# A change to a kernel

A Trainium2 kernel in raw Bass for eight cores. Each change is traced through the code before it is run; then its result is given, and at the end why.

## The inputs

From the reference program:

~~~python
D_MODEL = 1024
BATCH = 32
SEQ = 2048
DEPTH = 4
MEM_LEN = 256
POOL_WIDTH = D_MODEL // 4
POOL_GROUPS = 4
POOL_WINDOWS = (2, 4, 8, 16)
HEAD_DIM = 64
ATTN_WIDTH = 3 * D_MODEL // 8
ATTN_HEADS = ATTN_WIDTH // HEAD_DIM
DILATED_PATTERNS = ((128, 1), (512, 4), (2048, 16))
ATTN_BLOCK = 128
LRU_WIDTH = 3 * D_MODEL // 8
LRU_BLOCKS = 6
LRU_CONV = 4
LRU_C = 8.0
MIX_WIDTH = POOL_WIDTH + ATTN_WIDTH + LRU_WIDTH
IN_WIDTH = POOL_WIDTH + 3 * ATTN_WIDTH + 2 * LRU_WIDTH
MEM_HEADS = 4
MEM_HEAD_DIM = D_MODEL // MEM_HEADS
D_FF = 2816
FFN_CONV = 3
EPS = 1e-6
def setup_inputs(seed: int = 0) -> dict:
    key = jax.random.key(seed)
    ks = jax.random.split(key, 32)
    L = DEPTH
    gw = POOL_WIDTH // POOL_GROUPS
    bw = LRU_WIDTH // LRU_BLOCKS
    def nrm(k, shape, scale):
        return jax.random.normal(k, shape, jnp.float32) * scale
    a0 = jax.random.uniform(ks[14], (L, LRU_WIDTH), jnp.float32, 0.9, 0.999)
    return {
        'x': nrm(ks[0], (BATCH, SEQ, D_MODEL), 1.0),
        'mem': nrm(ks[1], (BATCH, MEM_LEN, D_MODEL), 1.0),
        'norm_mix': 1.0 + nrm(ks[2], (L, D_MODEL), 0.1),
        'w_in': nrm(ks[3], (L, D_MODEL, IN_WIDTH), D_MODEL ** -0.5),
        'pool_w': nrm(ks[4], (L, POOL_GROUPS, gw, gw), gw ** -0.5),
        'pool_scale': 1.0 + nrm(ks[5], (L, POOL_WIDTH), 0.1),
        'q_gain': 1.0 + nrm(ks[6], (L, HEAD_DIM), 0.1),
        'k_gain': 1.0 + nrm(ks[7], (L, HEAD_DIM), 0.1),
        'lru_conv_w': nrm(ks[8], (L, LRU_CONV, LRU_WIDTH), LRU_CONV ** -0.5),
        'lru_conv_b': nrm(ks[9], (L, LRU_WIDTH), 0.02),
        'lru_wa': nrm(ks[10], (L, LRU_BLOCKS, bw, bw), bw ** -0.5),
        'lru_ba': nrm(ks[11], (L, LRU_WIDTH), 0.02),
        'lru_wx': nrm(ks[12], (L, LRU_BLOCKS, bw, bw), bw ** -0.5),
        'lru_bx': nrm(ks[13], (L, LRU_WIDTH), 0.02),
        'lru_lambda': jnp.log(a0) - jnp.log1p(-a0),
        'w_out': nrm(ks[15], (L, MIX_WIDTH, D_MODEL), MIX_WIDTH ** -0.5),
        'norm_mem': 1.0 + nrm(ks[16], (L, D_MODEL), 0.1),
        'norm_memkv': 1.0 + nrm(ks[17], (L, D_MODEL), 0.1),
        'w_q_mem': nrm(ks[18], (L, D_MODEL, D_MODEL), D_MODEL ** -0.5),
        'w_kv_mem': nrm(ks[19], (L, D_MODEL, 2 * D_MODEL), D_MODEL ** -0.5),
        'mq_gain': 1.0 + nrm(ks[20], (L, MEM_HEAD_DIM), 0.1),
        'mk_gain': 1.0 + nrm(ks[21], (L, MEM_HEAD_DIM), 0.1),
        'w_o_mem': nrm(ks[22], (L, D_MODEL, D_MODEL), D_MODEL ** -0.5),
        'norm_ffn': 1.0 + nrm(ks[23], (L, D_MODEL), 0.1),
        'w_up': nrm(ks[24], (L, D_MODEL, 2 * D_FF), D_MODEL ** -0.5),
        'ffn_conv_w': nrm(ks[25], (L, FFN_CONV, D_FF), FFN_CONV ** -0.5),
        'ffn_conv_b': nrm(ks[26], (L, D_FF), 0.02),
        'w_down': nrm(ks[27], (L, D_FF, D_MODEL), D_FF ** -0.5),
    }
~~~

## The kernel

This version passes the check below. Parts that the changes do not touch are left out, as marked.

~~~python
import bisect
from contextlib import ExitStack
import numpy as np
import concourse.bass as bass
import concourse.mybir as mybir
from concourse.bass_utils import run_bass_kernel_spmd
F32 = mybir.dt.float32
BF16 = mybir.dt.bfloat16
AF = mybir.ActivationFunctionType
ALU = mybir.AluOpType
D = 1024
SEQ = 2048
DEPTH = 4
NCORE = 8
MEM = 256
DFF = 2816
NJ = DFF // 128
HJ = NJ // 2
INW = 2176
EPS = 1e-6
TT = 512
NTT = SEQ // TT
PATTERNS = ((128, 1), (512, 4), (2048, 16))
NWF = 3
NWM = 3
# ... lines 26 to 31 stand in the diff
class _Op:
    __slots__ = ("eng", "fns", "deps", "sig", "semi", "val", "dma", "dsem", "dval", "idx", "prio", "cost", "tab", "kb",
                 "nwait", "succ", "t0", "stg", "ts")
class Prog:
    ENGS = ("pe", "act", "dve", "pool", "sp")
    LAT = {"pe": 0.22, "act": 0.16, "dve": 0.12, "pool": 0.2, "sp": 0.1}
    TABLE = 1.28
    def __init__(self, nc, es):
        self.nc = nc
        self.es = es
        self.ops = []
# ... lines 43 to 46 left out
        self.rank = 0
        self.stg = ''
# ... lines 49 to 51 left out
    def op(self, eng, fns, reads=(), writes=(), dma=None, cost=0.1, tab=None, kb=0):
        o = _Op()
        o.eng = eng
        o.fns = fns if isinstance(fns, list) else [fns]
        o.sig = False
        o.dma = dma
        o.idx = len(self.ops)
        o.prio = (self.rank, o.idx)
        o.cost = cost
        o.tab = tab
        o.kb = kb
        o.stg = self.stg
# ... lines 64 to 66 left out
        for k in reads:
            w = lastw.get(k)
            if w is not None:
                deps.add(w)
            if k[0] in ("M", "F"):
                deps.update(x for x in readers.get(k, ()) if x.eng != eng)
# ... lines 73 to 83 left out
        for k in reads:
# ... lines 85 to 87 left out
            else:
                rl.append(o)
        self.ops.append(o)
# ... lines 91 to 97 left out
    def pe(self, fns, r=(), w=()):
        fl = fns if isinstance(fns, list) else [fns]
        c = 0.0
        for f in fl:
            c += max(self._free(f[1][2]), 64) / 2400.0 + 0.004
        return self.op("pe", fl, r, w, cost=c)
    def act(self, fn, r=(), w=()):
        kw = fn[2]
        c = 0.165 + self._free(kw["out"]) / 1200.0
        for k in ("scale", "bias"):
            if not isinstance(kw.get(k, 0.0), (int, float)):
                c += 0.05
        f = kw["func"]
        tab = None
        if f in (AF.Gelu_apprx_tanh, AF.Tanh):
            tab = "G"
        elif f in (AF.Exp, AF.Ln):
            tab = "E"
        return self.op("act", fn, r, w, cost=c, tab=tab)
# ... lines 117 to 125 left out
            c = 0.15 + n / 960.0
        if m == "tensor_tensor" and o.dtype == BF16 and kw["in0"].dtype == BF16 and kw["in1"].dtype == BF16:
            c = 0.15 + n / 1900.0
        return self.op("dve", fn, r, w, cost=c)
    def pool(self, fn, r=(), w=()):
# ... lines 131 to 137 stand in the diff
            o.nwait = len(o.deps)
        for o in ops:
            for d in o.deps:
                d.succ.append(o)
        ready = {e: [] for e in self.ENGS}
# ... lines 143 to 153 left out
        def make_ready(o, t):
            o.t0 = t
            lst = aready[o.tab] if o.eng == "act" else ready[o.eng]
            bisect.insort(lst, (o.prio, o), key=lambda z: z[0])
        def pick_act(t):
            cur = table[0]
            best = None
            for tb in ((None, cur) if cur is not None else (None, "G", "E")):
# ... lines 162 to 164 left out
            if cur is not None:
                other = "E" if cur == "G" else "G"
# ... lines 167 to 178 left out
            aready[best[1].tab].pop(0)
# ... lines 180 to 211 left out
        while events:
            nt, _, kind, x = events.pop()
# ... lines 214 to 231 left out
        self.ops = order
    def emit(self):
# ... lines 234 to 239 left out
        cur = {}
        for o in self.ops:
            if o.dma is not None:
                ent = self.dma_sems.get(o.dma)
                if ent is None:
                    ent = [self._new_sem("d_" + o.dma), 0]
                    self.dma_sems[o.dma] = ent
# ... lines 247 to 267 left out
        def run(engname, e):
            waited = {}
            for o in per_eng[engname]:
                need = {}
                for d in o.deps:
                    if d.dma is not None:
                        j = bisect.bisect_left(dma_idx[d.dma], o.idx) - 1
                        sem, val = d.dsem, dma_hist[d.dma][j][1]
# ... lines 276 to 280 left out
                for key, (sem, val) in need.items():
                    if waited.get(key, 0) < val:
# ... lines 283 to 293 left out
        with nc.Block() as block:
            @block.tensor
            def _(e): run("pe", e)
            @block.scalar
            def _(e): run("act", e)
            @block.vector
            def _(e): run("dve", e)
            @block.gpsimd
            def _(e): run("pool", e)
            @block.sync
            def _(e): run("sp", e)
def _piece(W, rows, cols):
    blk = np.stack([np.concatenate([W[r:r + 128, c:c + 128] for c in cols], axis=1) for r in rows], axis=1)
    return blk.reshape(128, -1)
def weight_pieces_layer(inp, l):
# ... lines 309 to 318 left out
    rows = [640, 768, 896, 0, 128, 256, 384, 512]
# ... lines 320 to 333 left out
        for oc in range(8):
            out.append(("dn%d_%d" % (part, oc), HJ, 128, _piece(w_down, drows, [oc * 128])))
    return out
class SP:
# ... lines 338 to 345 left out
    PER_LAYER = n
# ... lines 347 to 376 left out
def const_tables():
    slopes = np.array([2.0 ** (-8.0 * (h + 1) / 6) for h in range(6)], np.float64)
    j = np.arange(128)[:, None].astype(np.float64); i = np.arange(128)[None, :].astype(np.float64)
    E = np.zeros((128, 18, 2, 128), np.float64)
    for p, (w, d) in enumerate(PATTERNS):
        for h in range(6):
            S = slopes[h] * d
# ... lines 384 to 391 left out
        for hh in range(2):
# ... lines 393 to 397 left out
def build_program(nseq=4, nlayers=DEPTH, piece_meta=None):
    nc = bass.Bass("TRN2", target_bir_lowering=False)
    per_layer_elems = sum(k * n for _, k, n in piece_meta)
# ... lines 401 to 408 left out
    hD = nc.dram_tensor("hD", [nseq, D, SEQ], F32, kind="Internal").ap()
    nfD = nc.dram_tensor("nfD", [2, NTT, 128, 8 * TT], BF16, kind="Internal").ap()
    es = ExitStack()
    with es:
        P = Prog(nc, es)
        sb = lambda name, shape, dt: es.enter_context(nc.sbuf_tensor(name, shape, dt))
        hn = sb("hn", [128, 8, SEQ], BF16)
        mix = sb("mix", [128, 8, SEQ], BF16)
        kv = sb("kv", [128, 2, SEQ], BF16)
        scr = sb("scr", [128, 12, TT], F32)
        smallb = sb("smallb", [128, 7, TT], BF16)
        rsb = sb("rsb", [128, 2, TT], F32)
        sqb = sb("sqb", [128, 4, TT], BF16)
        Eb = sb("Eb", [128, 18, 256], BF16)
        hnf = sb("hnf", [128, 2, 8, TT], BF16)
        ffa = sb("ffa", [128, HJ, 2 * TT], BF16)
# ... lines 425 to 428 left out
        spt = sb("spt", [128, DEPTH, SP.PER_LAYER], F32)
        bdt = sb("bdt", [128, 8, 128], BF16)
        cst = sb("cst", [128, 34], F32)
        der = sb("der", [128, 12], F32)
        tails = sb("tails", [128, NJ, 2], F32)
        onesd = sb("onesd", [128, 128], BF16)
        onesh = sb("onesh", [128, 128], BF16)
        ones = sb("ones", [128, 128], BF16)
        bones = sb("bones", [128, 128], BF16)
        ident = sb("ident", [128, 128], BF16)
        idf = scr[:, 11, 0:128]
        memn = smallb[:, 0:4, :].rearrange("p a b -> p (a b)").rearrange("p (c m) -> p c m", c=8)
# ... lines 441 to 449 stand in the diff
        psb_ = es.enter_context(nc.psum_tensor("psb", [128, TT], F32))
        psu = es.enter_context(nc.psum_tensor("psu", [128, TT], F32))
        psv = es.enter_context(nc.psum_tensor("psv", [128, TT], F32))
        mbank = [psM[:, 0, :], psM[:, 1, :], psa[:, :], psb_[:, :]]
        fbank = [psu[:, :], psv[:, :], psG[:, 0:TT], psG[:, TT:2 * TT]]
        FK = [("F", 2), ("F", 3), ("F", 0), ("F", 1)]
        st = {"m": 0, "wf": 0, "wm": 0, "sq": 0, "hc": 0, "t1": 0, "rs": 0}
# ... lines 457 to 460 left out
        def mb():
            i = nxt("m", 4)
            return mbank[i], ("M", i)
# ... lines 464 to 466 left out
        for i, (nm, kc, n) in enumerate(piece_meta):
            index[nm] = (o_, kc, n)
            o_ += kc * n
        def weight(ring, l, nm):
            off, kc, n = index[nm]
            off += l * per_layer_elems
            if ring == "wf":
                slot = nxt("wf", NWF)
                dst = wfs[:, slot, 0:kc * n]
            else:
                slot = nxt("wm", NWM)
                dst = wms[:, slot, 0:kc * n]
            key = (ring, slot)
            P.dma(_I("dma_start", out=dst, in_=wst[:, off:off + kc * n]), "%s%d" % (ring, slot), kc * n * 128 * 2 / 1000.0,
                  w=[key], q="pool")
            return dst.rearrange("p (k n) -> p k n", k=kc), key
        P.dma(_I("dma_start", out=spt[:].rearrange("p a b -> p (a b)"), in_=spd), "c0", 300, w=["spt"])
        P.dma(_I("dma_start", out=cst[:], in_=cstd), "c1", 20, w=["cst"])
        P.dma(_I("dma_start", out=Eb[:].rearrange("p a b -> p (a b)"), in_=Ed), "c2", 1200, w=["Eb"], q="pool")
        P.dve(_I("memset", ones[:], 1.0), w=["ones"])
        P.dve(_I("memset", onesd[:], 1.0 / D), w=["onesd"])
        P.dve(_I("memset", onesh[:], 1.0 / 256.0), w=["onesh"])
        P.dve(_I("memset", bones[:], 0.0), w=["bones"])
        P.dve(_I("memset", bones[0:64, 0:64], 1.0 / 64.0), w=["bones"])
        P.dve(_I("memset", bones[64:128, 64:128], 1.0 / 64.0), w=["bones"])
        P.pool(_I("memset", idf[:], 1.0), w=[("scr", 11)])
        P.pool(_I("affine_select", out=idf[:], in_=idf[:], pattern=[[-1, 128]], compare_op=ALU.is_equal,
                  fill=0.0, base=0, channel_multiplier=1), r=[("scr", 11)], w=[("scr", 11)])
        P.dve(_I("tensor_copy", out=ident[:], in_=idf[:]), r=[("scr", 11)], w=["ident"])
# ... lines 496 to 504 stand in the diff
            P.dve(_I("tensor_tensor", out=out, in0=a, in1=b, op=op), r=r, w=w)
        def stt(out, a, s, b, r, w, op0=ALU.mult, op1=ALU.mult):
            P.dve(_I("scalar_tensor_tensor", out=out, in0=a, scalar=s, in1=b, op0=op0, op1=op1), r=r, w=w)
        def ts_(out, a, s1, s2, op0, op1, r, w):
            if op1 is None:
# ... lines 510 to 512 left out
        def S(i): return scr[:, i, :]
        def SK(i): return ("scr", i)
        def rstd(ps, pk, N):
            slot = nxt("rs", 2)
            rs = rsb[:, slot, 0:N]
            act(rs, ps[:, 0:N], AF.Ln, [pk], [("rsb", slot)], bias=EPS)
            act(rs, rs, AF.Exp, [("rsb", slot)], [("rsb", slot)], scale=-0.5)
            return rs, ("rsb", slot)
        def sumsq(srcs, keys, wmat, wkey, N):
            ps, pk = mb()
            n = len(srcs)
            for i in range(n):
                q = nxt("sq", 4)
                sq = sqb[:, q, 0:N]
                act(sq, srcs[i], AF.Square, [keys[i]] if not isinstance(keys[i], list) else keys[i], [("sqb", q)])
# ... lines 528 to 536 stand in the diff
            P.dma(_I("dma_start", out=bdt[:].rearrange("p a b -> p (a b)"), in_=bdd[:, l * 1024:(l + 1) * 1024]), "bd", 262,
                  w=["bdt"], q="pool")
            act(der[:, 0:3], spc(l, "llam", 0, 3), AF.Exp, ["spt"], ["der"], scale=-1.0)
            act(der[:, 0:3], der[:, 0:3], AF.Ln, ["der"], ["der"], bias=1.0)
            ts_(der[:, 0:3], der[:, 0:3], -4.0, None, ALU.mult, None, ["der"], ["der"])
            ts_(der[:, 3:4], spc(l, "q_gain"), 0.125, None, ALU.mult, None, ["spt", "der"], ["der"])
            ts_(der[:, 4:6], spc(l, "mqg", 0, 2), 1.0 / 16.0, None, ALU.mult, None, ["spt", "der"], ["der"])
            ts_(der[:, 6:9], spc(l, "lba", 0, 3), 0.5, None, ALU.mult, None, ["spt", "der"], ["der"])
            ts_(der[:, 9:12], spc(l, "lbx", 0, 3), 0.5, None, ALU.mult, None, ["spt", "der"], ["der"])
        def norm1(s, l):
            src = hsrc(s, l)
            for tt in range(NTT):
                ts = slice(tt * TT, (tt + 1) * TT)
                sl = [(8 * tt + c) % 12 for c in range(8)]
                for c in range(8):
                    P.dma(_I("dma_start", out=S(sl[c]), in_=src[s, c * 128:(c + 1) * 128, ts]), "nx%d" % sl[c], 262,
                          r=[("hD", s, c, tt)], w=[SK(sl[c])])
                rs, rk = sumsq([S(i) for i in sl], [SK(i) for i in sl], onesd, "onesd", TT)
                for c in range(8):
                    stt(hn[:, c, ts], S(sl[c]), spc(l, "g_mix", c), rs, [SK(sl[c]), rk, "spt"], [("hn", c, tt)])
        def qkv_units(l, c):
            w = {}
            def unit(i, tt):
# ... lines 560 to 563 left out
                wp, wk = w["qk"] if i < 2 else w["v"]
                cb = i if i < 2 else 0
                ts = slice(tt * TT, (tt + 1) * TT)
                ps, pk = mb()
                mm_group(ps, pk, [wp[:, kc, cb * 128:(cb + 1) * 128] for kc in range(8)], [hn[:, kc, ts] for kc in range(8)],
                         [wk] + hnk(tt))
                if i == 2:
                    act(kv[:, 1, ts], ps, AF.Identity, [pk], [("kv", 1, tt)])
                    return
                rs, rk = sumsq([ps], [pk], bones, "bones", TT)
                if i == 0:
                    stt(mix[:, 5 + c, ts], ps, der[:, 3:4], rs, [pk, rk, "der"], [("mix", 5 + c, tt)])
                else:
                    stt(kv[:, 0, ts], ps, spc(l, "k_gain"), rs, [pk, rk, "spt"], [("kv", 0, tt)])
            return [lambda i=i, tt=tt: unit(i, tt) for i in range(3) for tt in range(NTT)]
        def stage_lru(l, fill):
# ... lines 580 to 582 left out
            def a_unit(n):
# ... lines 584 to 587 left out
                wp, wk = wps[j]
                ts = slice(tt * TT, (tt + 1) * TT)
# ... lines 590 to 604 left out
            def b_unit(n):
                j, tt = units[n]
                ts = slice(tt * TT, (tt + 1) * TT)
# ... lines 608 to 641 left out
        def stage_pool(l):
            wp, wk = weight("wm", l, "pool")
# ... lines 644 to 650 left out
            for c in range(2):
                for tt in range(NTT):
                    ts = slice(tt * TT, (tt + 1) * TT)
# ... lines 654 to 664 left out
                pl = mix[:, 3 + c, :]
                plk = [("mix", 3 + c, tt) for tt in range(NTT)]
                for (lo, hi, F, fk) in ((0, 64, sA, AK), (64, 128, sB, BK)):
                    stt(pl[lo:hi, 16:SEQ], F[lo:hi, 16:SEQ], cst[lo:hi, 32 + c:33 + c], u[lo:hi, 16:SEQ],
                        fk + UK + ["cst"], plk, op1=ALU.subtract)
                    tt_(F[lo:hi, 0:16], F[lo:hi, 0:16], cst[lo:hi, c * 16:(c + 1) * 16], ALU.mult, fk + ["cst"], fk)
                    tt_(pl[lo:hi, 0:16], F[lo:hi, 0:16], u[lo:hi, 0:16], ALU.subtract, fk + UK, plk)
                for tt in range(NTT):
                    ts = slice(tt * TT, (tt + 1) * TT)
                    ps, pk = mb()
                    mm_group(ps, pk, [bdt[:, c, :]], [mix[:, 3 + c, ts]], ["bdt", ("mix", 3 + c, tt)])
                    act(mix[:, 3 + c, ts], ps, AF.Identity, [pk, "spt"], [("mix", 3 + c, tt)], scale=spc(l, "pool_scale", c))
        def stage_attn(c, first):
            acc = scr[:, 0:8, :].rearrange("p (a b) c -> p a (b c)", a=2)
            vt = scr[:, 8:12, :].rearrange("p a b -> p (a b)").bitcast(BF16).rearrange("p (n h k) -> p n h k", n=16, h=2)
            def VK(n): return SK(8 + n // 4)
            if first:
                P.pool(_I("memset", vt[:, :, :, 64:128].rearrange("p n h k -> p (n h) k"), 1.0), w=[SK(i) for i in range(8, 12)])
            qa = [("mix", 5 + c, tt) for tt in range(NTT)]
            ka = [("kv", 0, tt) for tt in range(NTT)]
            va = [("kv", 1, tt) for tt in range(NTT)]
            qx = mix[:, 5 + c, :]
            kx = kv[:, 0, :]
            vx = kv[:, 1, :]
            for p, (w_, d) in enumerate(PATTERNS):
                nb = (SEQ // d) // 128
                tiles = [(r, kb) for r in range(d) for kb in range(nb)]
                def tok(n, cnt=128):
                    r, kb = tiles[n]
                    s0 = kb * 128 * d + r
                    return slice(s0, s0 + (cnt - 1) * d + 1, d)
                def vbatch(b):
                    ob = 2 + b % 2
                    P.pe([_I("matmul", mbank[ob][:, i * 128:(i + 1) * 128], vx[:, tok(4 * b + i)], ident[:], start=True, stop=True)
# ... lines 699 to 734 stand in the diff
                        av_ = acc[:, :, tok(2 * m, 256)]
                        ov = o.rearrange("p (a b) -> p a b", a=2)
                        s0 = kb * 128 * d
                        tts = range(s0 // TT, (s0 + 256 * d - 1) // TT + 1)
                    else:
                        av_ = acc.rearrange("p a (i r) -> p a i r", r=d)[:, :, :, r:r + 2].rearrange("p a i r -> p a r i")
                        ov = o.rearrange("p (a r i) -> p a r i", a=2, r=2)
                        tts = range(NTT)
                    ak = [SK(hh * 4 + tt) for hh in range(2) for tt in tts]
                    if p == 0:
# ... lines 745 to 756 stand in the diff
                ts = slice(tt * TT, (tt + 1) * TT)
                ak = [SK(tt), SK(4 + tt)]
                rk = [("rsb", 0), ("rsb", 1)]
                act(tmp, acc[64:128, :, ts], AF.Ln, ak, rk)
                act(tmp, tmp, AF.Exp, rk, rk, scale=-1.0)
                for hh in range(2):
                    tt_(mix[hh * 64:(hh + 1) * 64, 5 + c, ts], acc[0:64, hh, ts], tmp[:, hh, :], ALU.mult, ak + rk,
                        [("mix", 5 + c, tt)])
        def mem_kv(l, s):
            memf = scr[:, 0:4, :].rearrange("p a b -> p (a b)").rearrange("p (c m) -> p c m", c=8)
            MK = [SK(i) for i in range(4)]
            MNK = [("smb", i) for i in range(4)]; KNK = [SK(4), SK(5)]; VMK = [SK(6), SK(7)]
            P.dma(_I("dma_start", out=memf, in_=memT[s].rearrange("(c p) m -> p c m", p=128)), "memf", 1049, w=MK)
            rs, rk = sumsq([memf[:, c, :] for c in range(8)], [MK] * 8, onesd, "onesd", MEM)
            for c in range(8):
                stt(memn[:, c, :], memf[:, c, :], spc(l, "g_memkv", c), rs, MK + [rk, "spt"], MNK)
            for i in range(4):
                wp, wk = weight("wm", l, "mk%d" % i)
                bj = []
                for j in range(2):
                    ps, pk = mb()
                    bj.append((ps, pk))
                    mm_group(ps[:, 0:MEM], pk, [wp[:, kc, j * 128:(j + 1) * 128] for kc in range(8)],
                             [memn[:, kc, :] for kc in range(8)], [wk] + MNK)
                rs, rk = sumsq([b[0][:, 0:MEM] for b in bj], [b[1] for b in bj], onesh, "onesh", MEM)
                for j in range(2):
                    stt(kn[:, 2 * i + j, :], bj[j][0][:, 0:MEM], spc(l, "mkg", j), rs, [bj[j][1], rk, "spt"], KNK)
            for i in range(4):
                wp, wk = weight("wm", l, "mv%d" % i)
                for mbk in range(2):
                    ps, pk = mb()
# ... lines 788 to 852 stand in the diff
            norm1(s, l)
            P.stg = '%d.%d lru' % (l, s)
            fill = qkv_units(l, 0)
            stage_lru(l, fill)
            for f in fill:
                f()
            P.stg = '%d.%d pool' % (l, s)
            stage_pool(l)
            for c in range(3):
                P.stg = '%d.%d attn%d' % (l, s, c)
                if c > 0:
                    for f in qkv_units(l, c):
                        f()
# ... lines 866 to 877 stand in the diff
                          r=[("nfD", s % 2, tt)], w=[("hnf", t2)])
                for part in range(2):
                    P.stg = '%d.%d F%d%d' % (l, s, blk, part)
                    for jj in range(HJ):
                        j = part * HJ + jj
                        wp, wk = weight("wf", l, "up%d" % j)
                        sl = nxt("t1", NT1)
# ... lines 885 to 891 stand in the diff
                            k1 = ("t1", sl, t2)
                            act(t1[:, hs], psG[:, hs], AF.Identity, [("F", t2), "spt"], [k1], scale=w0, bias=spc(l, "fcb", j))
                            a = t2 * TT
                            e = a + TT
                            gk = [("F", 0)] if t2 == 0 else [("F", 0), ("F", 1)]
                            for k, wv in ((1, w1), (2, w2)):
                                lo = a if t2 == 1 else k
                                stt(t1[:, lo:e], psG[:, lo - k:e - k], wv, t1[:, lo:e], gk + [k1, "spt"], [k1], op1=ALU.add)
                            if t2 == 0 and blk == 1:
                                stt(t1[:, 0:2], tails[:, j, 0:2], w2, t1[:, 0:2], [("tl", j), k1, "spt"], [k1], op1=ALU.add)
                                stt(t1[:, 0:1], tails[:, j, 1:2], w1, t1[:, 0:1], [("tl", j), k1, "spt"], [k1], op1=ALU.add)
                        if blk == 0:
                            P.dve(_I("tensor_copy", out=tails[:, j, :], in_=psG[:, 2 * TT - 2:2 * TT]), r=[("F", 1)], w=[("tl", j)])
                        tk = [("t1", sl, 0), ("t1", sl, 1)]
                        act(t1, t1, AF.Gelu_apprx_tanh, tk, tk)
# ... lines 907 to 913 stand in the diff
                        wp, wk = weight("wf", l, "dn%d_%d" % (part, oc))
                        for t2 in range(2):
                            tt = 2 * blk + t2
                            ts = slice(tt * TT, (tt + 1) * TT)
                            hs = nxt("hc", NHC)
                            P.dma(_I("dma_start", out=hch[:, hs, :], in_=hD[s, oc * 128:(oc + 1) * 128, ts]), "hl%d" % hs, 262,
                                  r=[("hD", s, oc, tt)], w=[("hch", hs)])
# ... lines 921 to 927 stand in the diff
                            wkey = ("out", s, oc, tt) if fin else ("hD", s, oc, tt)
                            P.dma(_I("dma_start", out=dst[s, oc * 128:(oc + 1) * 128, ts], in_=hch[:, hs, :]), "hw%d" % hs, 262,
                                  r=[("hch", hs)], w=[wkey])
        jobs = []
        for s0 in range(0, nseq, 2):
            for l in range(nlayers):
                for s in range(s0, min(s0 + 2, nseq)):
# ... lines 935 to 948 stand in the diff
        build_program.est = P.est
        build_program.P = P
    return nc
def host_prepare(inp, nlayers=DEPTH):
    pieces = [weight_pieces_layer(inp, l) for l in range(DEPTH)]
    meta = [(nm, k, n) for nm, k, n, _ in pieces[0]]
    wst = np.concatenate([a for l in range(DEPTH) for _, _, _, a in pieces[l]], axis=1)
# ... lines 956 to 959 left out
def kernel(**inputs):
    inp = {k: np.asarray(v) for k, v in inputs.items()}
# ... lines 962 to 969 left out
    for c in range(NCORE):
# ... lines 971 to 973 left out
        in_maps.append(m)
# ... lines 975 to 977 left out
~~~

## The check

Each version is built for the chip and then run in the instruction-level simulator with its race detector on. The run must end, and the outputs must be finite and agree with the reference within bounds. A version can fail by a data race, a semaphore race, a deadlock, NaN or inf, wrong values, a read of memory that it has not written, or a refusal by the build. The simulator fills memory that was never written with NaN and refuses most reads of bytes that still belong to an earlier tile.

## Change 1, to the kernel above

~~~diff
--- before.py
+++ after.py
@@ -26,6 +26,9 @@
 SLOT_E = 2048
 NT1 = 3
 NHC = 3
+LAG = 2
+NSB = 7
+FCUT = 3
 SEM_LIMIT = 30000
 def _I(m, *a, **k):
     return (m, a, k)
@@ -131,7 +134,29 @@
         return self.op("pool", fn, r, w, cost=1.0)
     def dma(self, fn, sem, kb, r=(), w=(), q="sp"):
         return self.op(q, fn, r, w, dma=sem, cost=0.55 if q == "pool" else 0.08, kb=kb)
+    MW = (("norm1", 60.0), ("lru", 140.0), ("pool", 40.0), ("attn0", 80.0), ("attn1", 90.0), ("attn2", 90.0),
+          ("memkv", 30.0), ("tail0", 150.0), ("tail1", 150.0))
+    FW = (("F00", 1.0), ("F01", 1.0), ("F10", 1.0), ("F11", 1.0))
+    FSPAN = (-0.03, 0.95)
+    def balance(self):
+        groups = {}
+        for o in self.ops:
+            groups.setdefault((o.prio[0], o.stg), []).append(o)
+        span = {}
+        for tab, (lo, hi) in ((self.MW, (0.0, 1.0)), (self.FW, self.FSPAN)):
+            tot = sum(w for _, w in tab)
+            c = 0.0
+            for nm, w in tab:
+                span[nm] = (lo + (hi - lo) * c / tot, lo + (hi - lo) * (c + w) / tot)
+                c += w
+        for (rank, stg), ol in groups.items():
+            nm = stg.split(' ')[-1]
+            a, b = span.get(nm, (0.0, 0.0))
+            n = len(ol)
+            for i, o in enumerate(ol):
+                o.prio = (rank + a + (b - a) * i / n, o.idx)
     def schedule(self):
+        self.balance()
         ops = self.ops
         for o in ops:
             o.succ = []
@@ -441,9 +466,6 @@
         kn = scr[:, 4:6, :].rearrange("p a b -> p (a b)").bitcast(BF16).rearrange("p (c m) -> p c m", c=8)
         vmem = scr[:, 6:8, :].rearrange("p a b -> p (a b)").bitcast(BF16).rearrange("p (c m) -> p c m", c=2)
         hnflat = hn[:].rearrange("p a b -> p (a b)")
-        HT = hnflat[:, 0:8192].bitcast(F32).rearrange("p (c t) -> p c t", c=8)
-        TP = hnflat[:, 8192:12288].rearrange("p (c t) -> p c t", c=8)
-        TQ = hnflat[:, 12288:16384].rearrange("p (c t) -> p c t", c=8)
         psM = es.enter_context(nc.psum_tensor("psM", [128, 2, TT], F32))
         psG = es.enter_context(nc.psum_tensor("psG", [128, 2 * TT], F32))
         psa = es.enter_context(nc.psum_tensor("psa", [128, TT], F32))
@@ -496,9 +518,11 @@
         def spc(l, name, j=0, w=1):
             o = SP.off[name] + j
             return spt[:, l, o:o + w]
-        def mm_group(ps, pk, lhs, rhs, rkeys):
+        def mm_group(ps, pk, lhs, rhs, rkeys, cut=64):
             n = len(lhs)
-            P.pe([_I("matmul", ps, lhs[i], rhs[i], start=(i == 0), stop=(i == n - 1)) for i in range(n)], r=rkeys, w=[pk])
+            for a in range(0, n, cut):
+                P.pe([_I("matmul", ps, lhs[i], rhs[i], start=(i == 0), stop=(i == n - 1)) for i in range(a, min(a + cut, n))],
+                     r=rkeys, w=[pk])
         def act(out, in_, func, r, w, **k):
             P.act(_I("activation", out=out, in_=in_, func=func, **k), r=r, w=w)
         def tt_(out, a, b, op, r, w):
@@ -528,9 +552,6 @@
                 P.pe(_I("matmul", ps[:, 0:N], wmat[:], sq, start=(i == 0), stop=(i == n - 1)), r=[("sqb", q), wkey], w=[pk])
             return rstd(ps, pk, N)
         def hnk(tt): return [("hn", c, tt) for c in range(8)]
-        def HTK(c): return [("hn", c // 2, 2 * (c % 2)), ("hn", c // 2, 2 * (c % 2) + 1)]
-        def TPK(c): return ("hn", 4 + c // 4, c % 4)
-        def TQK(c): return ("hn", 6 + c // 4, c % 4)
         def hsrc(s, l):
             return xT if l == 0 else hD
         def setup(l):
@@ -699,36 +720,51 @@
                           for i in range(4)], r=va + ["ident"], w=[("M", ob)])
                     act(vt[:, 4 * b:4 * b + 4, :, 0:64].rearrange("p n h k -> p (n h) k"),
                         mbank[ob].rearrange("p (n k) -> p n k", k=64), AF.Identity, [("M", ob)], [SK(8 + b)])
-                def scores(n):
-                    r, kb = tiles[n]
-                    W = 256 if kb + 1 < nb else 128
-                    for hh in range(2):
-                        rows = slice(hh * 64, (hh + 1) * 64)
-                        P.pe(_I("matmul", psM[:, hh, 0:W], kx[rows, tok(n)], qx[rows, tok(n, W)], start=True, stop=True),
-                             r=qa + ka, w=[("M", hh)])
-                    es_ = 4 + n % 3
-                    pe_ = smallb[:, es_, :].rearrange("p (a b) -> p a b", a=2)
-                    act(pe_[:, :, 0:W], psM[:, :, 0:W], AF.Exp, [("M", 0), ("M", 1)], [("smb", es_)])
-                    pt = smallb[:, n % 4, :].rearrange("p (a b) -> p a b", a=2)
-                    tt_(pt[:, :, 0:W], pe_[:, :, 0:W], Eb[:, p * 6 + 2 * c:p * 6 + 2 * c + 2, 0:W], ALU.mult,
-                        [("smb", es_), "Eb"], [("smb", n % 4)])
+                def scores(m, hh):
+                    k = 2 * m + hh
+                    sl = k % NSB
+                    rows = slice(hh * 64, (hh + 1) * 64)
+                    W = [256 if tiles[2 * m + b][1] + 1 < nb else 128 for b in range(2)]
+                    bank = psM[:, hh, :]
+                    P.pe([_I("matmul", bank[:, b * 256:b * 256 + W[b]], kx[rows, tok(2 * m + b)], qx[rows, tok(2 * m + b, W[b])],
+                             start=True, stop=True) for b in range(2)], r=qa + ka, w=[("M", hh)])
+                    e = Eb[:, p * 6 + 2 * c + hh, :]
+                    pt = smallb[:, sl, :]
+                    if W[0] == W[1]:
+                        ptv = pt.rearrange("p (b w) -> p b w", b=2)[:, :, 0:W[0]]
+                        act(ptv, bank.rearrange("p (b w) -> p b w", b=2)[:, :, 0:W[0]], AF.Exp, [("M", hh)], [("smb", sl)])
+                        tt_(ptv, ptv, e[:, 0:W[0]].unsqueeze(1).broadcast_to([128, 2, W[0]]), ALU.mult,
+                            [("smb", sl), "Eb"], [("smb", sl)])
+                    else:
+                        act(pt[:, 0:384], bank[:, 0:384], AF.Exp, [("M", hh)], [("smb", sl)])
+                        tt_(pt[:, 0:256], pt[:, 0:256], e, ALU.mult, [("smb", sl), "Eb"], [("smb", sl)])
+                        tt_(pt[:, 256:384], pt[:, 256:384], e[:, 0:128], ALU.mult, [("smb", sl), "Eb"], [("smb", sl)])
                 def av(m):
                     ob = 2 + m % 2
                     o = mbank[ob]
                     fns = []
                     rk = set()
+                    wide = tiles[2 * m][1] + 1 < nb
                     for hh in range(2):
-                        for b in range(2):
-                            n = 2 * m + b
-                            kb = tiles[n][1]
-                            reg = o[:, hh * 256 + b * 128:hh * 256 + (b + 1) * 128]
-                            src = [(n, 0)] + ([(n - 1, 1)] if kb > 0 else [])
-                            for i, (t, half) in enumerate(src):
-                                fns.append(_I("matmul", reg, vt[:, t, hh, :],
-                                              smallb[:, t % 4, hh * 256 + half * 128:hh * 256 + half * 128 + 128],
-                                              start=(i == 0), stop=(i == len(src) - 1)))
-                                rk.add(("smb", t % 4))
-                                rk.add(VK(t))
+                        k = 2 * m + hh
+                        cur = smallb[:, k % NSB, :]
+                        reg = o[:, hh * 256:hh * 256 + 256]
+                        rk.add(("smb", k % NSB))
+                        rk.add(VK(2 * m))
+                        if wide:
+                            pv = tiles[2 * m][1] > 0
+                            fns.append(_I("matmul", reg, vt[:, 2 * m, hh, :], cur[:, 0:256], start=True, stop=False))
+                            fns.append(_I("matmul", reg[:, 128:256], vt[:, 2 * m + 1, hh, :], cur[:, 256:384], start=False, stop=not pv))
+                            if pv:
+                                k2 = k - 2
+                                rk.add(("smb", k2 % NSB))
+                                rk.add(VK(2 * m - 1))
+                                fns.append(_I("matmul", reg[:, 0:128], vt[:, 2 * m - 1, hh, :], smallb[:, k2 % NSB, 384:512],
+                                              start=False, stop=True))
+                        else:
+                            for b in range(2):
+                                fns.append(_I("matmul", reg[:, b * 128:(b + 1) * 128], vt[:, 2 * m + b, hh, :],
+                                              cur[:, b * 256:b * 256 + 128], start=True, stop=True))
                     P.pe(fns, r=sorted(rk), w=[("M", ob)])
                     r, kb = tiles[2 * m]
                     if nb > 1:
@@ -745,12 +781,13 @@
                         P.dve(_I("tensor_copy", out=av_, in_=ov), r=[("M", ob)], w=ak)
                     else:
                         tt_(av_, ov, av_, ALU.add, [("M", ob)] + ak, ak)
-                for b in range(4):
-                    vbatch(b)
-                    for n in range(4 * b, 4 * b + 4):
-                        if n >= 3 and n % 2 == 1:
-                            av((n - 3) // 2)
-                        scores(n)
+                for m in range(8):
+                    if m % 2 == 0:
+                        vbatch(m // 2)
+                    scores(m, 0)
+                    scores(m, 1)
+                    if m > 0:
+                        av(m - 1)
                 av(7)
             tmp = rsb[0:64, :, :]
             for tt in range(NTT):
@@ -788,65 +825,88 @@
                     mm_group(ps[:, 0:256], pk, [memn[:, kc, mbk * 128:(mbk + 1) * 128] for kc in range(8)],
                              [wp[:, kc, :] for kc in range(8)], [wk] + MNK)
                     act(vmem[:, mbk, i * 256:(i + 1) * 256], ps[:, 0:256], AF.Identity, [pk], VMK)
-        def tail_tile(l, s, tt):
+        def tail_pair(l, s, pr):
             KNK = [SK(4), SK(5)]; VMK = [SK(6), SK(7)]
-            ts = slice(tt * TT, (tt + 1) * TT)
             src = hsrc(s, l)
-            for c in range(8):
-                P.dma(_I("dma_start", out=HT[:, c, :], in_=src[s, c * 128:(c + 1) * 128, ts]), "ht%d" % c, 262,
-                      r=[("hD", s, c, tt)], w=HTK(c))
-            def proj_add(nm, rhs, rkeys):
+            tts = (2 * pr, 2 * pr + 1)
+            tsl = [slice(tt * TT, (tt + 1) * TT) for tt in tts]
+            def H(q, c):
+                o = q * 8192 + c * 1024
+                return hnflat[:, o:o + 1024].bitcast(F32)
+            def HK(q, c):
+                return [("hn", 4 * q + c // 2, 2 * (c % 2)), ("hn", 4 * q + c // 2, 2 * (c % 2) + 1)]
+            def TPc(q, c):
+                return mix[:, c, tsl[q]]
+            def TPK(q, c):
+                return ("mix", c, tts[q])
+            tq1 = scr[:, 0:4, :].rearrange("p a b -> p (a b)").bitcast(BF16)
+            def TQc(q, c):
+                return kv[:, c // 4, (c % 4) * TT:(c % 4 + 1) * TT] if q == 0 else tq1[:, c * TT:(c + 1) * TT]
+            def TQK(q, c):
+                return ("kv", c // 4, c % 4) if q == 0 else SK(c // 2)
+            for q in range(2):
+                for c in range(8):
+                    P.dma(_I("dma_start", out=H(q, c), in_=src[s, c * 128:(c + 1) * 128, tsl[q]]), "ht%d%d" % (q, c), 262,
+                          r=[("hD", s, c, tts[q])], w=HK(q, c))
+            def proj_add(nm, ch, chk):
                 for i in range(4):
                     wp, wk = weight("wm", l, "%s%d" % (nm, i))
-                    for m in range(2):
-                        oc = 2 * i + m
-                        ps, pk = mb()
-                        mm_group(ps, pk, [wp[:, kc, m * 128:(m + 1) * 128] for kc in range(8)], rhs, [wk] + rkeys)
-                        tt_(HT[:, oc, :], ps, HT[:, oc, :], ALU.add, [pk] + HTK(oc), HTK(oc))
-            def norm(gname, dst, dk):
-                rs, rk = sumsq([HT[:, c, :] for c in range(8)], [HTK(c) for c in range(8)], onesd, "onesd", TT)
+                    for q in range(2):
+                        for m in range(2):
+                            oc = 2 * i + m
+                            ps, pk = mb()
+                            mm_group(ps, pk, [wp[:, kc, m * 128:(m + 1) * 128] for kc in range(8)],
+                                     [ch(q, k) for k in range(8)], [wk] + [chk(q, k) for k in range(8)])
+                            tt_(H(q, oc), ps, H(q, oc), ALU.add, [pk] + HK(q, oc), HK(q, oc))
+            def norm(gname, q):
+                rs, rk = sumsq([H(q, c) for c in range(8)], [HK(q, c) for c in range(8)], onesd, "onesd", TT)
                 for c in range(8):
-                    stt(dst[:, c, :], HT[:, c, :], spc(l, gname, c), rs, HTK(c) + [rk, "spt"], [dk(c)])
-            proj_add("wo", [mix[:, k, ts] for k in range(8)], [("mix", k, tt) for k in range(8)])
-            norm("g_mem", TP, TPK)
+                    stt(TPc(q, c), H(q, c), spc(l, gname, c), rs, HK(q, c) + [rk, "spt"], [TPK(q, c)])
+            proj_add("wo", TPc, TPK)
+            for q in range(2):
+                norm("g_mem", q)
             for i in range(4):
                 wp, wk = weight("wm", l, "mq%d" % i)
-                bj = []
-                for j in range(2):
+                for q in range(2):
+                    bj = []
+                    for j in range(2):
+                        ps, pk = mb()
+                        bj.append((ps, pk))
+                        mm_group(ps, pk, [wp[:, kc, j * 128:(j + 1) * 128] for kc in range(8)], [TPc(q, kc) for kc in range(8)],
+                                 [wk] + [TPK(q, kc) for kc in range(8)])
+                    rs, rk = sumsq([b[0] for b in bj], [b[1] for b in bj], onesh, "onesh", TT)
+                    for j in range(2):
+                        stt(TQc(q, 2 * i + j), bj[j][0], der[:, 4 + j:5 + j], rs, [bj[j][1], rk, "der"], [TQK(q, 2 * i + j)])
+            for i in range(4):
+                for q in range(2):
+                    pts = []
+                    for mbk in range(2):
+                        ps, pk = mb()
+                        mm_group(ps, pk, [kn[:, 2 * i + j, mbk * 128:(mbk + 1) * 128] for j in range(2)],
+                                 [TQc(q, 2 * i + j) for j in range(2)], KNK + [TQK(q, 2 * i + j) for j in range(2)])
+                        sl = mbk + 2 * ((2 * i + q) % 3)
+                        act(smallb[:, sl, :], ps, AF.Exp, [pk], [("smb", sl)])
+                        pts.append((smallb[:, sl, :], ("smb", sl)))
                     ps, pk = mb()
-                    bj.append((ps, pk))
-                    mm_group(ps, pk, [wp[:, kc, j * 128:(j + 1) * 128] for kc in range(8)], [TP[:, kc, :] for kc in range(8)],
-                             [wk] + [TPK(kc) for kc in range(8)])
-                rs, rk = sumsq([b[0] for b in bj], [b[1] for b in bj], onesh, "onesh", TT)
-                for j in range(2):
-                    stt(TQ[:, 2 * i + j, :], bj[j][0], der[:, 4 + j:5 + j], rs, [bj[j][1], rk, "der"], [TQK(2 * i + j)])
-            for i in range(4):
-                pts = []
-                for mbk in range(2):
-                    ps, pk = mb()
-                    mm_group(ps, pk, [kn[:, 2 * i + j, mbk * 128:(mbk + 1) * 128] for j in range(2)],
-                             [TQ[:, 2 * i + j, :] for j in range(2)], KNK + [TQK(2 * i + j) for j in range(2)])
-                    sl = mbk + 2 * (i % 2)
-                    act(smallb[:, sl, :], ps, AF.Exp, [pk], [("smb", sl)])
-                    pts.append((smallb[:, sl, :], ("smb", sl)))
-                ps, pk = mb()
-                mm_group(ps, pk, [ones[:], ones[:]], [pts[0][0], pts[1][0]], ["ones", pts[0][1], pts[1][1]])
-                rd = S(8 + (i % 2))
-                rdk = SK(8 + (i % 2))
-                act(rd, ps, AF.Ln, [pk], [rdk])
-                act(rd, rd, AF.Exp, [rdk], [rdk], scale=-1.0)
-                for j in range(2):
-                    ps, pk = mb()
-                    mm_group(ps, pk, [vmem[:, mbk, i * 256 + j * 128:i * 256 + (j + 1) * 128] for mbk in range(2)],
-                             [pts[0][0], pts[1][0]], VMK + [pts[0][1], pts[1][1]])
-                    tt_(TP[:, 2 * i + j, :], ps, rd, ALU.mult, [pk, rdk], [TPK(2 * i + j)])
-            proj_add("mo", [TP[:, k, :] for k in range(8)], [TPK(k) for k in range(8)])
-            norm("g_ffn", TQ, TQK)
-            for c in range(8):
-                P.dma(_I("dma_start", out=hD[s, c * 128:(c + 1) * 128, ts], in_=HT[:, c, :]), "hs%d" % c, 262,
-                      r=HTK(c), w=[("hD", s, c, tt)])
-            P.dma(_I("dma_start", out=nfD[s % 2, tt], in_=TQ[:].rearrange("p c t -> p (c t)")), "nf", 1049,
-                  r=[TQK(c) for c in range(8)], w=[("nfD", s % 2, tt)])
+                    mm_group(ps, pk, [ones[:], ones[:]], [pts[0][0], pts[1][0]], ["ones", pts[0][1], pts[1][1]])
+                    ri = 8 + (2 * i + q) % 4
+                    rd = S(ri)
+                    rdk = SK(ri)
+                    act(rd, ps, AF.Ln, [pk], [rdk])
+                    act(rd, rd, AF.Exp, [rdk], [rdk], scale=-1.0)
+                    for j in range(2):
+                        ps, pk = mb()
+                        mm_group(ps, pk, [vmem[:, mbk, i * 256 + j * 128:i * 256 + (j + 1) * 128] for mbk in range(2)],
+                                 [pts[0][0], pts[1][0]], VMK + [pts[0][1], pts[1][1]])
+                        tt_(TQc(q, 2 * i + j), ps, rd, ALU.mult, [pk, rdk], [TQK(q, 2 * i + j)])
+            proj_add("mo", TQc, TQK)
+            for q in range(2):
+                norm("g_ffn", q)
+                for c in range(8):
+                    P.dma(_I("dma_start", out=hD[s, c * 128:(c + 1) * 128, tsl[q]], in_=H(q, c)), "hs%d%d" % (q, c), 262,
+                          r=HK(q, c), w=[("hD", s, c, tts[q])])
+                P.dma(_I("dma_start", out=nfD[s % 2, tts[q]].rearrange("p (c t) -> p c t", c=8), in_=mix[:, :, tsl[q]]),
+                      "nf%d" % q, 1049, r=[TPK(q, c) for c in range(8)], w=[("nfD", s % 2, tts[q])])
         def M_job(s, l):
             P.stg = '%d.%d norm1' % (l, s)
             setup(l)
@@ -866,12 +926,13 @@
                 stage_attn(c, c == 0)
             P.stg = '%d.%d memkv' % (l, s)
             mem_kv(l, s)
-            for tt in range(NTT):
-                P.stg = '%d.%d tail%d' % (l, s, tt)
-                tail_tile(l, s, tt)
+            for pr in range(2):
+                P.stg = '%d.%d tail%d' % (l, s, pr)
+                tail_pair(l, s, pr)
         def F_job(s, l):
             last = l == nlayers - 1
             for blk in range(2):
+                P.stg = '%d.%d F%d0' % (l, s, blk)
                 for t2 in range(2):
                     tt = 2 * blk + t2
                     P.dma(_I("dma_start", out=hnf[:, t2, :, :].rearrange("p c t -> p (c t)"), in_=nfD[s % 2, tt]), "hf%d" % t2, 1049,
@@ -885,7 +946,7 @@
                         t1 = t1b[:, sl, :]
                         for t2 in range(2):
                             mm_group(psG[:, t2 * TT:(t2 + 1) * TT], ("F", t2), [wp[:, kc, 0:128] for kc in range(8)],
-                                     [hnf[:, t2, kc, :] for kc in range(8)], [wk, ("hnf", t2)])
+                                     [hnf[:, t2, kc, :] for kc in range(8)], [wk, ("hnf", t2)], FCUT)
                         w0 = spc(l, "fcw", j); w1 = spc(l, "fcw", 22 + j); w2 = spc(l, "fcw", 44 + j)
                         for t2 in range(2):
                             hs = slice(t2 * TT, (t2 + 1) * TT)
@@ -907,7 +968,7 @@
                         for t2 in range(2):
                             ps, pk = fbank[t2], FK[t2]
                             mm_group(ps, pk, [wp[:, kc, 128:256] for kc in range(8)], [hnf[:, t2, kc, :] for kc in range(8)],
-                                     [wk, ("hnf", t2)])
+                                     [wk, ("hnf", t2)], FCUT)
                             tt_(ffa[:, jj, t2 * TT:(t2 + 1) * TT], ps, t1[:, t2 * TT:(t2 + 1) * TT], ALU.mult, [pk] + tk,
                                 [("ffa", jj, t2)])
                     for oc in range(8):
@@ -921,7 +982,7 @@
                             b = (2 * oc + t2) % 4
                             ps, pk = fbank[b], FK[b]
                             mm_group(ps, pk, [wp[:, k, :] for k in range(HJ)], [ffa[:, k, t2 * TT:(t2 + 1) * TT] for k in range(HJ)],
-                                     [wk] + [("ffa", k, t2) for k in range(HJ)])
+                                     [wk] + [("ffa", k, t2) for k in range(HJ)], FCUT)
                             tt_(hch[:, hs, :], ps, hch[:, hs, :], ALU.add, [pk, ("hch", hs)], [("hch", hs)])
                             fin = last and part == 1
                             dst = outT if fin else hD
@@ -935,14 +996,15 @@
                     jobs.append((s, l))
         for k, (s, l) in enumerate(jobs):
             if k > 0 and jobs[k - 1][0] != s:
-                P.rank = 2 * k + 1
+                P.rank = k
                 F_job(*jobs[k - 1])
-            P.rank = 2 * k
+            P.rank = k
             M_job(s, l)
             if k + 1 == len(jobs) or jobs[k + 1][0] == s:
-                P.rank = 2 * k + 3
+                P.rank = k + 1
                 F_job(s, l)
         P.rank = 10 ** 6
+        P.stg = 'end'
         P.op("sp", lambda e: None, [("out", s, oc, tt) for s in range(nseq) for oc in range(8) for tt in range(NTT)])
         P.schedule()
         P.emit()
~~~

### Trace

1. Hunks in order.
- Constants `LAG` (unused), `NSB = 7` (slots of `smallb`), `FCUT = 3`.
- `balance()` rewrites `o.prio`; no buffers.
- `HT`, `TP`, `TQ` and their key helpers are removed.
- `mm_group` splits a group into PE ops of `cut` matmuls on one key `pk`.
- `scores(m, hh)`: bank `psM[:, hh, :]`, slot `k % 7`, in-place Exp product, broadcast operand on `Eb`.
- `av(m)`: new accumulation order in `mbank[2 + m % 2]`; new driver loop.
- `tail_pair`: `H` in `hn`, `TPc` in `mix`, `TQc` in `kv` or `scr[:, 0:4]`, slots `smb` 0..5, `rd` in `scr` 8..11, DMA semaphores `ht%d%d`, `hs%d%d`, `nf%d`.
- `F_job` passes `FCUT`; ranks become k and k+1.

2. Does `balance` reorder dependent work? It changes only priorities. Dependencies are formed in `op` from keys in trace order. `make_ready` takes an op with `nwait = len(o.deps)` in view, so the schedule stays a topological order, and `emit` runs on `self.ops = order`. The write half of `op` and the readiness test are left out. The printed read half adds `lastw` and, for `M` and `F` keys, readers on other engines. A stage name missing from `span` gets (0, 0). Tuples `(float, idx)` still compare.

3. Can a split group be broken? With n = 8 the ops hold matmuls 0-2, 3-5, 6-7; with HJ = 11 they hold 0-2, 3-5, 6-8, 9-10. `start=(i == 0)` and `stop=(i == n - 1)` use the global index. Each piece has `w=[pk]`, the same form `sumsq` uses for its one-matmul ops. M ops interleaved between pieces write `psM`, `psa`, `psb_`, while F groups write `psG` halves, `psu`, `psv`. Each is 512 fp32, one bank, so no foreign `start=True` clears an open group's bits. The consumer reads `lastw`, the last piece.

4. Scores shapes. Pattern 0: nb = 16, W = [256, 256] for m = 0..6, and [256, 128] for m = 7. Pattern 1: nb = 4, tiles 2m have kb 0 or 2, giving [256, 256] for even m and [256, 128] for odd m. Pattern 2: nb = 1, W = [128, 128]. Outputs lie in columns 0:256 and 256:256+W[1] of one bank. The second `start=True` clears bits only. The Trainium skill page "PSUM — Partial Sum Buffer" states that the data stays readable. The Exp reads 0:512, 0:384, or 0:128 with 256:384, exactly the written columns. hh = 0 and hh = 1 are different row tiles and go to banks `("M", 0)` and `("M", 1)`, so they share no bank. Query range for pattern 1, r = 3, kb = 2: s0 = 1027, last token 1027 + 255·4 = 2047, in bounds.

5. The product. `ptv` is bf16 in SBUF, input and output identical. The second input is `[128, 2, W]` with step 0 in a later dim, dim 0 stepping one row, and both inputs start at partition 0. No element is written twice. The DVE op reads `("smb", sl)`, whose last writer is the Exp.

6. Slot ring. `av(m - 1)` is traced after `scores(m, 1)` and reads k = 2m-2, 2m-1 and k2 = 2m-4, 2m-3. The live span is 2m-4..2m+1, six values under seven slots. m = 3: slots 2,3,4,5 are read, 6 and 0 are new. m = 7: k = 10..13 give 3,4,5,6; k = 14,15 give 0,1. `av(7)` reads 12..15, slots 5,6,0,1. All are distinct, and every slot read is in `rk`.

7. Is `smallb[:, k2 % NSB, 384:512]` written? It is the second half of tile 2m-1, present only when that W was 256. `pv` holds when kb(2m) > 0. Pattern 0: tile 2m-1 ≤ 13 has kb+1 < 16. Pattern 1: odd m, tile 2m-1 has kb = 1. Both have W = 256. For even m of pattern 1, `pv` is false and the unwritten 384:512 of the previous pair is not read.

8. PSUM flags in `av`. For hh = 0, matmul 1 starts over columns 0:256 and sets their bits on all quadrants (lhsT is 128 wide). Matmul 2 adds tile 2m+1's own block onto 128:256; matmul 3 adds tile 2m-1's second half onto 0:128. Query block 2m thus gets keys 2m and 2m-1, and block 2m+1 gets 2m+1 and 2m, as the old `src` list gave. The hh = 1 start clears the bank only after hh = 0 is complete in `fns`. The Trainium skill page "PSUM — Partial Sum Buffer" states matmuls start and complete in program order. The `stop=True` lands on a sub-region; the same page says `last_mm` has no observable effect on hardware.

9. `vt` keys. `VK(2m)` covers tile 2m+1, since (2m+1)//4 = 2m//4. `vbatch(m // 2)` precedes its first use: `av(2)` needs batch 1 (and tile 3 of batch 0), traced at m = 2. `vbatch` shares banks 2 and 3 with `av` under `("M", ob)`.

10. Tail aliasing. `H(q, c)` starts at q·8192 + c·1024 bf16 elements, which is `hn` row 4q + c//2, tiles 2(c%2) and 2(c%2)+1, matching `HK`. H(1,7) ends at 16384. `TQc(0, c)` is `kv[c//4]`, tile c%4, matching `TQK`. `tq1` is 4096 bf16, and chunk c lies in `scr` slot c//2 = `SK(c // 2)`. `kn` and `vmem` in slots 4..7 stay untouched. `memf` in slots 0..3 is last read in `mem_kv` under the same keys.

11. Tail values. All `wo` groups for both q are traced before `norm("g_mem", q)` overwrites `mix`. Pair 0 touches only tiles 0 and 1, so pair 1 still finds the mixer output in tiles 2 and 3. `TQc(q, 2i+j)` is overwritten with the head output after both score groups of head i have read it; later heads use other chunks. `mo` reads all eight after i = 3. `norm("g_ffn", q)` writes `mix` after the `mq` reads, and `nfD` receives it in (c t) order, as `hnf` loads it. Slots: 2i+q = 0,1,2,3,7 give pairs (0,1), (2,3), (4,5), (0,1), (2,3) and `ri` 8,9,10,11,11. `rd` overwrites `vt`'s ones; the next job refills them under `if first`. The `mq` block takes `mb()` three times from four banks, so `sumsq` never lands on a live `bj` bank.

12. DMA semaphores. Each `ht`, `hs`, `nf` name maps to one SBUF region per q. Pair 1's `ht` load writes `HK(q, c)`, which pair 0's `hs` store reads, and the next `hs` follows it. The next `nf%d` store is behind that chain: its norm depends on `H` loaded after `hs`, not on `nf` itself. Pair 0's `nf0` is therefore not explicitly waited on before pair 1's `nf0`. A waiter takes `dma_hist[d.dma][j][1]`, the total of every DMA on that semaphore placed before it, which needs both complete if both precede it. A waiter placed between them could meet a later increment only if pair 0's store outlasted a whole tail pair. The removed code had the single `nf` name guarded by the `TQK` overwrite; that guard is gone. The lines that build `dma_idx` and any same-semaphore chaining are left out. The count grows by 8 + 8 + 1 = 17; the total is not printed, against the 256 on the core, of which some are reserved.

13. Weighing. No fault certain on every schedule was found. The possible one is the unguarded reuse of `nf0`/`nf1` (step 12), a semaphore race that the printed lines neither close nor show. Next in risk is the sub-region accumulation in `av`, closed by `cur[:, 0:256], start=True, stop=False`, which sets the bits of all 256 columns first. The version is forecast to pass.

Verdict before the run: it passes the check (chance of passing: 62 in 100).

### Result

The version passed the check.

## Why change 1 passed

A near version failed with a data race:

~~~text
PsumBankConflict: PSUM bank conflict (core 0): PE WRITE(psM) and the earlier PE WRITE(psM) both use PSUM bank 0, partitions 0-31, and nothing orders them: the earlier instruction is PE instruction #425 and engine PE is only synchronized with PE instructions through #421. PSUM collision: two Tensor Engine matmuls from different row tiles (stationary operands at SBUF partitions 0 and 64, tiling mode 64x128) write the same PSUM bank quadrant (partitions 0-127 and 0-127) without ordering. The PE array runs different row tiles of one tiling mode concurrently; on trn2 this is NRT error 1004 (PSUM_COLLISION) at 4 or more fp32 columns per matmul and silently wrong sums at 1-2 columns.
[cut]
~~~

From that version to this one (the hunks that bear on the fault; 2 others are left out):

~~~diff
--- before.py
+++ after.py
@@ -721,19 +721,23 @@
                     act(vt[:, 4 * b:4 * b + 4, :, 0:64].rearrange("p n h k -> p (n h) k"),
                         mbank[ob].rearrange("p (n k) -> p n k", k=64), AF.Identity, [("M", ob)], [SK(8 + b)])
-                def scores(n):
-                    r, kb = tiles[n]
-                    W = 256 if kb + 1 < nb else 128
-                    sb_ = n % 2
-                    sv = psM[:, sb_, :].rearrange("p (a b) -> p a b", a=2)
-                    fns = []
-                    for hh in range(2):
-                        rows = slice(hh * 64, (hh + 1) * 64)
-                        fns.append(_I("matmul", sv[:, hh, 0:W], kx[rows, tok(n)], qx[rows, tok(n, W)], start=True, stop=True))
-                    P.pe(fns, r=qa + ka, w=[("M", sb_)])
-                    sl = n % NSB
-                    pt = smallb[:, sl, :].rearrange("p (a b) -> p a b", a=2)
-                    act(pt[:, :, 0:W], sv[:, :, 0:W], AF.Exp, [("M", sb_)], [("smb", sl)])
-                    tt_(pt[:, :, 0:W], pt[:, :, 0:W], Eb[:, p * 6 + 2 * c:p * 6 + 2 * c + 2, 0:W], ALU.mult,
-                        [("smb", sl), "Eb"], [("smb", sl)])
+                def scores(m, hh):
+                    k = 2 * m + hh
+                    sl = k % NSB
+                    rows = slice(hh * 64, (hh + 1) * 64)
+                    W = [256 if tiles[2 * m + b][1] + 1 < nb else 128 for b in range(2)]
+                    bank = psM[:, hh, :]
+                    P.pe([_I("matmul", bank[:, b * 256:b * 256 + W[b]], kx[rows, tok(2 * m + b)], qx[rows, tok(2 * m + b, W[b])],
+                             start=True, stop=True) for b in range(2)], r=qa + ka, w=[("M", hh)])
+                    e = Eb[:, p * 6 + 2 * c + hh, :]
+                    pt = smallb[:, sl, :]
+                    if W[0] == W[1]:
+                        ptv = pt.rearrange("p (b w) -> p b w", b=2)[:, :, 0:W[0]]
+                        act(ptv, bank.rearrange("p (b w) -> p b w", b=2)[:, :, 0:W[0]], AF.Exp, [("M", hh)], [("smb", sl)])
+                        tt_(ptv, ptv, e[:, 0:W[0]].unsqueeze(1).broadcast_to([128, 2, W[0]]), ALU.mult,
+                            [("smb", sl), "Eb"], [("smb", sl)])
+                    else:
+                        act(pt[:, 0:384], bank[:, 0:384], AF.Exp, [("M", hh)], [("smb", sl)])
+                        tt_(pt[:, 0:256], pt[:, 0:256], e, ALU.mult, [("smb", sl), "Eb"], [("smb", sl)])
+                        tt_(pt[:, 256:384], pt[:, 256:384], e[:, 0:128], ALU.mult, [("smb", sl), "Eb"], [("smb", sl)])
                 def av(m):
                     ob = 2 + m % 2
~~~

The tightest spot is the score matmuls. `rows = slice(hh * 64, (hh + 1) * 64)` starts the stationary operand `kx[rows, ...]` at partition 0 or 64, so the two heads are different row tiles. The deciding rule comes from the Trainium skill page "PSUM — Partial Sum Buffer": different row tiles must not write one bank at the same time, and software has to keep them apart. The message states the same rule with the same thresholds, so the two agree.

`bank = psM[:, hh, :]` keeps it right. Each head gets its own 512-column fp32 bank. The two matmuls that share a bank (`b` = 0, 1, columns from 0 and from 256) use the same `rows`. The kernel before the change had the same protection through `psM[:, hh, 0:W]`.

The near version chose the bank by tile, `sb_ = n % 2`, and wrote both heads into it through `sv[:, hh, 0:W]`. Both matmuls sat in one `fns` list under the key `("M", sb_)`. The message reports two PE writes to `psM`, bank 0, with stationary operands at partitions 0 and 64 and no ordering. These are likely the two heads of one even `n`; the message names no line. At 128 or 256 columns per matmul, that page gives error 1004. Neither version was run on a chip (not run).

The trace in hindsight. Step 4 decided it: "different row tiles and go to banks `("M", 0)` and `("M", 1)`". Step 13 left that place out of its ranking and put `nf0`/`nf1` and `av` first.

Step 12 is false in one point: `nf%d` does not map to one SBUF region per q. Its source `mix[:, :, tsl[q]]` is tile q in pair 0 and tile q + 2 in pair 1, which is why no key of the source orders the two stores.

Steps 2 and 3 rested on the left-out write half of `op`, and step 12 on the left-out `dma_idx` lines. The pass settles, for the build and the simulator, the step-0 `Eb` operand (step 5) and the sub-region accumulation (step 8). The `nf%d` reuse of step 12 stands in the passing version and raised no semaphore race on this schedule. Whether a wait there needs it ordered, and what would order it, is not printed, and its behaviour on a chip is not run.

To carry over. When a change repacks matmul outputs into PSUM banks and the stationary operands start at different partitions (here 0 and 64), list each bank's writers with their start partitions. Different row tiles of one tiling mode that write the same bank quadrant need separate banks, or a wait or an explicit drain between them, even when their columns are disjoint.
